# A change to a kernel

A Trainium2 kernel in raw Bass. Each change is traced through the code before it is run; then its result is given, and at the end why.

## The inputs

From the reference program:

~~~python
D_MODEL = 1024
BATCH = 1
SEQ = 512
DEPTH = 1
D_MIX = D_MODEL
HEAD_DIM = 64
N_Q_HEADS = 8
N_KV_HEADS = 2
Q_PER_KV = N_Q_HEADS // N_KV_HEADS
D_ATTN = N_Q_HEADS * HEAD_DIM
D_CONV = D_MIX - D_ATTN
CONV_WIDTH = 31
WINDOW = 128
BLOCK = 128
N_BUCKETS = 32
MAX_EXACT = N_BUCKETS // 2
MAX_DISTANCE = 128
D_FF = int(math.ceil(8 * D_MODEL / 3 / 256) * 256)
EPS = 1e-6
D_Q = N_Q_HEADS * HEAD_DIM
D_KV = N_KV_HEADS * HEAD_DIM
D_IN = D_Q + 2 * D_KV + 2 * D_CONV
A_GROUPS = 4
A_GROUP_DIM = 128
A_WIDTH = A_GROUPS * A_GROUP_DIM
CHUNK = 128
N_HEADS = 4
HEAD_DIM_2 = 128
B_WIDTH = N_HEADS * HEAD_DIM_2
KV_LATENT = 256
ROT_DIM = HEAD_DIM_2 // 4
IDX_HEADS = 4
IDX_DIM = 64
IDX_ROT = IDX_DIM // 4
TOPK_MAX = 256
Q_BLOCK = 128
ROPE_THETA = 500000.0
N_BRANCHES = 2
PEER_HEADS = 8
PEER_KEY_DIM = 256
PEER_HALF = PEER_KEY_DIM // 2
N_KEYS = 128
N_EXPERTS = N_KEYS * N_KEYS
PEER_TOPK = 16
PEER_BLOCK = 128
IN_WIDTH = sum(SPLITS)
_drawn_inputs = setup_inputs
def setup_inputs(seed=0):
    out = dict(first_inputs(seed))
    for name, value in second_inputs(seed + 1).items():
        if name != "x":
            out[name + "_2"] = value
    return out
def setup_inputs(seed=0):
    import zlib
    import numpy as np
    out = dict(_drawn_inputs(seed))
    spreads = {}
    factors = {'conv_ln_b': 3.159,
     'attn_sinks': 7.174,
     'norm1_g_2': 5.615,
     'v_norm_g_2': 25.198,
     'v_norm_b_2': 24.584,
     'spatial_b_2': 2.785,
     'kv_norm_g_2': 8.0,
     'q_norm_g_2': 8.0,
     'k_norm_g_2': 8.0,
     'norm2_g_2': 56.396}
    for name, (base, spread) in spreads.items():
        noise = np.random.default_rng([zlib.crc32(name.encode()), seed]).standard_normal(out[name].shape)
        drawn = base * np.exp(spread * noise) if base else spread * noise
        out[name] = __import__('jax').numpy.asarray(drawn.astype(out[name].dtype))
    for name, factor in factors.items():
        out[name] = (out[name] * factor).astype(out[name].dtype)
    return out
~~~

## The kernel

This version passes the check below. Parts that the changes do not touch are left out, as marked.

~~~python
import math
from contextlib import ExitStack
import numpy as np
import concourse.bass as bass
from concourse import mybir
F32 = mybir.dt.float32
F32R = mybir.dt.float32r
I32 = mybir.dt.int32
U32 = mybir.dt.uint32
ALU = mybir.AluOpType
ACT = mybir.ActivationFunctionType
AX_X = mybir.AxisListType.X
P = 128
T = 512
NT = T // P
D = 1024
KD = D // P
EPS = 1e-6
NEG = -1e30
TAKEN = -3e38
HD = 64
NH = 8
WIN = 128
BUCKETS = 32
TAPS = 31
CC = 4
FF = 2816
KF = FF // P
SKEW = 3 * P
# ... lines 30 to 64 left out
SCATTERS = [0, 2, 1, 2, 1, 2, 2, 1, 2, 1, 2]
# ... lines 66 to 84 left out
    after = min(slot, GATE_UPS) + max(min(slot, ups) - GATE_UPS, 0)
# ... lines 86 to 88 left out
    heads, part = divmod(row, len(SCATTERS))
    return min(heads * SEL + sum(SCATTERS[:part]), HS)
def slot_after_row(row):
    return next(n for n in range(3 * NEXP) if rows_until(n) > row)
# ... lines 93 to 106 left out
def block_pair_kernel(nc, A, onehot_rows, inv_freq, out):
    ctx = ExitStack()
    with ctx:
        def sb(name, shape, dt=F32, scope=ctx):
            return scope.enter_context(nc.sbuf_tensor(name, shape, dt))
        sems = {}
        def s(name):
            if name not in sems:
                sems[name] = ctx.enter_context(nc.semaphore(name))
            return sems[name]
# ... lines 117 to 120 left out
        def wait_full(eng, key):
            n = number[key]
            eng.wait_ge(s(f"full{n % 8}"), n // 8 + 1)
            return banks[n % 8]
        def wait_read(eng, key):
            n = number[key]
            eng.wait_ge(s(f"free{n % 8}"), n // 8 + 1)
        def frees(key):
            return s(f"free{number[key] % 8}")
        units = []
        unit_at = {}
        def unit(key, k, n, parts):
            unit_at[key] = len(units)
            units.append((k, n, parts))
        def chunked(w):
# ... lines 136 to 148 stand in the diff
            rows_unit("wo", A["w_out"], 0, i)
        for c in range(2):
            unit(("pw", c), CC, 2 * P, [(0, A["w_conv_pw"][c])])
# ... lines 152 to 186 left out
        def heads_of(i, per):
            first = (i % 2) * (NH // 2) + (i // 2) * per
# ... lines 189 to 192 left out
        ident = sb("ident", [P, P])
        ones = sb("ones", [P, P])
        eps = sb("eps", [P, 1])
        vec = sb("vec", [P, 64])
# ... lines 197 to 203 stand in the diff
        XL = sb("XL", [P, KD, T], F32R)
        with ExitStack() as under:
# ... lines 206 to 209 left out
        rt = sb("rt", [P, T])
# ... lines 211 to 214 left out
        rstd = sb("rstd", [P, T])
# ... lines 216 to 227 left out
        vec_col, at = {}, 0
# ... lines 229 to 231 left out
        NV = at
        def vcol(name, c):
            return vec[:, vec_col[name] + c:vec_col[name] + c + 1]
        with ExitStack() as sc:
            hpad = sb("hpad", [P, CC, TAPS - 1 + T], F32, sc)
            cacc = sb("cacc", [P, CC, T], F32, sc)
            sg = sb("sg", [P, 2, T], F32, sc)
            kk = sb("kk", [P, T], F32, sc)
            vT = sb("vT", [P, T], F32, sc)
            v1 = sb("v1", [P, NT, P], F32, sc)
            q1 = sb("q1", [P, 4, T], F32, sc)
            biasT = sb("biasT", [P, NH, 2 * P], F32, sc)
            sc1 = sb("sc1", [P, 2, NH, 2 * P], F32, sc)
            pT1 = sb("pT1", [P, NH, 2, P], F32, sc)
# ... lines 246 to 259 stand in the diff
        conv_out = fH[:, 9:21, :]
# ... lines 261 to 300 left out
        half_sum, row_sum, half_mean, y_root, y_rec, h_sum, h_root, h_rec = (rst[:, i, :] for i in range(8))
# ... lines 302 to 355 left out
        gate_cells = gd.rearrange("x p (t a) -> (x p t) a", a=1)
# ... lines 357 to 365 stand in the diff
            elif u in NORM_LOWS:
                eng.wait_ge(s("w_norm"), NORM_LOWS.index(u) + 1)
            elif u < LOW_BY_DVE:
                eng.wait_ge(s("w_lo"), sum(n not in BESIDE_TAPS and n not in NORM_LOWS for n in range(u + 1)))
# ... lines 370 to 373 left out
        def _(pe):
            taken = [0]
            def take(*key):
                n = taken[0]
                taken[0] += 1
                number[key] = n
                if n >= 8:
                    pe.wait_ge(s(f"free{n % 8}"), n // 8)
                return banks[n % 8]
            def full(last, *key):
                last.then_inc(s(f"full{number[key] % 8}"), 1)
# ... lines 385 to 390 left out
            def unit_views(key):
                u = unit_at[key]
                k, n, _ = units[u]
# ... lines 394 to 405 left out
            def tile(unit_key, key, tokens=T, **kw):
                out = take(*key)
                full(project(unit_key, out[:, 0:tokens], tokens=tokens, **kw), *key)
            def square_sum():
                for k in range(CC):
# ... lines 411 to 413 left out
                    if k < CC - 1:
                        mm.then_inc(s("squares_used"), 1)
                    else:
# ... lines 417 to 423 stand in the diff
                        for i, t in enumerate(tiles_of(half)):
                            at, c = (2 * j + i) * P, 2 * pair + j
                            mm = pe.transpose(out[:, at:at + P], yN[:, t, c * P:(c + 1) * P], ident[:, :])
                    full(mm, "xt", n, half, pair)
            def by_halves(n, keys, between=None):
                outs = {}
                def part(i, half):
                    unit_key, key = keys[i]
# ... lines 432 to 440 left out
                    if half == 1:
                        full(mm, *key)
                turned(n, 0)
                if between:
# ... lines 445 to 451 stand in the diff
            def rows_part(name, h, i, outs, xs, last, made, tokens=range(NT), begins=True, ready=None):
# ... lines 453 to 478 left out
            def prepare():
                pe.wait_ge(s("ident_made"), 2)
                pe.wait_ge(s("ones_made"), 2)
# ... lines 482 to 498 stand in the diff
                    tile(("q", c), ("q", c))
                    if c == 0:
                        wait_read(pe, ("vT", 0))
                        out = take("v", 0)
# ... lines 503 to 508 stand in the diff
                        wait_read(pe, key)
# ... lines 510 to 512 left out
                for i in range(NH // per):
                    out = take("sc", b, i)
                    for j in range(per):
                        h = heads_of(i, per).start + j
                        half = half_of(h)
# ... lines 518 to 524 stand in the diff
                    out = take("pT", b, i)
                    for j in range(2):
                        for kt in kts:
                            w = (kt if b else 0) * P
# ... lines 529 to 534 stand in the diff
                        wait_read(pe, ("pT", b, h // 2))
# ... lines 536 to 540 left out
            def last_chunk_taps(g):
                w0, w1 = TAP_GROUPS[g]
                out = take("cv", g)
# ... lines 544 to 561 stand in the diff
                out = take("cmean", 0)
                take("ss", 1)
                for c in range(CC):
                    if c < CC - 1:
                        pe.wait_ge(s("conv_done"), c + 1)
# ... lines 567 to 576 left out
                for c in range(2):
                    for j in range(2):
                        out = take("pw", 2 * c + j)
                        mm = project(("pw", c), out[:, :], col=j * P, x0=4,
                                     ready=("conv_lo", 0) if c == j == 0 else None)
# ... lines 582 to 588 left out
                    tile(("wg", c), ("fg", c))
# ... lines 590 to 790 left out
                        tile(("wq", hp), ("q2", hp))
# ... lines 792 to 855 left out
        def _(sp):
            def stream(u):
                k, n, parts = units[u]
                if u >= NR:
                    wait_low(sp, u - NR)
# ... lines 861 to 884 stand in the diff
                             allow_slow_non_contiguous=True).then_inc(s("pos_landed"), 16)
                sp.dma_start(invb[:, :], inv_freq.partition_broadcast(P)).then_inc(s("pos_landed"), 16)
                for j, w in enumerate(("w_uk_2", "w_uv_2")):
                    sp.dma_start(wukv[:, :, j * P:(j + 1) * P], chunked(A[w][0])).then_inc(s("wukv_landed"), 16)
                sp.dma_start(gkv[:, :], A["kv_norm_g_2"].partition_broadcast(P)).then_inc(s("gains_landed"), 16)
                sp.dma_start(gqk[:, 0, :], A["q_norm_g_2"].partition_broadcast(P)).then_inc(s("gains_landed"), 16)
                sp.dma_start(gqk[:, 1, :], A["k_norm_g_2"].partition_broadcast(P)).then_inc(s("gains_landed"), 16)
                sp.dma_start(gvb[:, 0, :], A["v_norm_g_2"].partition_broadcast(P)).then_inc(s("gains_landed"), 16)
                sp.dma_start(gvb[:, 1, :], A["v_norm_b_2"].partition_broadcast(P)).then_inc(s("gains_landed"), 16)
                sp.dma_start(bsb[:, :, :], A["spatial_b_2"].partition_broadcast(P)).then_inc(s("gains_landed"), 16)
# ... lines 895 to 898 left out
            def load_weighing(x):
# ... lines 900 to 904 left out
                if x >= NAG:
                    sp.dma_start(gr[:, x % NAG, :], gd[x]).then_inc(
# ... lines 907 to 912 stand in the diff
                    wait_full(sp, ("cv", NT - 1))
                    sp.dma_start(gain_row, A["mix_post_row"].partition_broadcast(P)).then_inc(s("post_row_landed"), 16)
                if u >= unit_at[("wg", 4)] and (u - unit_at[("wg", 4)]) % 4 == 0 and u < unit_at[("wg", 4)] + 4 * (NEXP // ZBLOCKS):
# ... lines 916 to 918 left out
                    sp.dma_start(gd[x:x + 2 * ZBLOCKS, :, half * ZRUN:(half + 1) * ZRUN].rearrange("x p t -> p x t"),
                                 zeros[:, :].unsqueeze(1).to_broadcast([P, 2 * ZBLOCKS, ZRUN])).then_inc(
# ... lines 921 to 955 left out
        def _(pool):
# ... lines 957 to 1013 left out
        def _(act):
# ... lines 1015 to 1035 left out
            def root_table():
                act.activation(unread[:, rooted[0]:rooted[0] + 1], eps[:, 0:1], ACT.Sqrt)
                rooted[0] += 1
# ... lines 1039 to 1044 left out
            def row_root(j, t):
                act.wait_ge(s("rows_squared"), 8 * j + 4 + t + 1)
                act.wait_ge(s("half_means"), j + 1)
                act.activation(y_root[:, t:t + 1], row_sum[:, t:t + 1], ACT.Sqrt, bias=half_mean[:, t:t + 1],
                               scale=1.0 / D).then_inc(s("y_roots"), 1)
            def norm_root(n, t):
# ... lines 1051 to 1055 left out
                else:
                    act.wait_ge(s(f"x_landed{t}"), 16)
                act.activation(junk, hN[:, t, :], ACT.Square, accum_out=h_sum[:, t:t + 1]).then_inc(s("norm_squared"), 1)
                act.wait_ge(s("norm_squared"), n * NT + t + 1)
                act.activation(h_root[:, t:t + 1], h_sum[:, t:t + 1], ACT.Sqrt, bias=eps[:, 0:1],
                               scale=1.0 / D).then_inc(s("norm_roots"), 1)
            def high_half(n, half, gain, chunks=range(KD)):
                tok = half_of_tokens(half)
                for c in chunks:
                    src = wait_full(act, ("xt", n, half, c // 2))
                    at = c % 2 * HALF
# ... lines 1067 to 1105 stand in the diff
                    if w >= len(tap_diag):
                        g = next(n for n, (w0, w1) in enumerate(TAP_GROUPS) if w0 <= w - len(tap_diag) < w1)
                        wait_full(act, ("cv", g))
                    at = w * CC + CC - 1
                    act.activation(tap_diag[w % len(tap_diag)], ident[:, :], ACT.Copy,
# ... lines 1111 to 1117 stand in the diff
                    for h in range(NH):
# ... lines 1119 to 1125 stand in the diff
                        if b and i == 0:
                            wait_full(act, ("o", b - 1))
# ... lines 1128 to 1133 stand in the diff
            def conv_tail():
                cast_to(("wo", 0, 1), 0)
# ... lines 1136 to 1140 left out
                for c in range(CC):
                    act.wait_ge(s("ln_scaled"), c + 1)
                    act.activation(cacc[:, c, :], cacc[:, c, :], ACT.Silu, bias=vcol("ln_b", c)).then_inc(s("conv_silu"), 1)
# ... lines 1144 to 1285 left out
                def exps(b):
                    act.wait_ge(s("amax"), b + 1)
                    for h in range(4):
                        last = act.activation(att[b][:, h, :], att[b][:, h, :], ACT.Exp, bias=amax[b % 2][:, h:h + 1],
                                              accum_out=ansum[b % 2][:, h:h + 1])
                    last.then_inc(s("exps2"), 1)
# ... lines 1292 to 1442 left out
        def _(dve):
            links = [0]
            def link(ins):
                links[0] += 1
                ins.then_inc(s("dve_link"), 1)
                dve.wait_ge(s("dve_link"), links[0])
            def step(ins):
                ins.then_inc(s("dve_link"), 1)
                links[0] += 1
                return links[0]
# ... lines 1453 to 1455 left out
            def scale_rows(n, t):
                dve.wait_ge(s("norm_roots"), n * NT + t + 1)
                link(dve.reciprocal(h_rec[:, t:t + 1], h_root[:, t:t + 1]))
                dve.tensor_scalar(yN[:, t, :], hN[:, t, :], h_rec[:, t:t + 1], None, ALU.mult).then_inc(s("rows_scaled"), 1)
# ... lines 1460 to 1466 stand in the diff
                                                    in1=XH[:, c, tok].bitcast(F32), op0=ALU.mult, op1=ALU.subtract)
                    if c % 2:
                        made.then_inc(frees(("xt", n, half, c // 2)), 1)
# ... lines 1470 to 1482 left out
            def rows_and_norm(j, gain):
# ... lines 1484 to 1492 left out
                for t in range(NT):
# ... lines 1494 to 1498 left out
                    if t:
                        scale_rows(n, t - 1)
                low_half(n, 0, gain, range(KD // 2))
# ... lines 1502 to 1508 stand in the diff
                at = hN[:, t, h * 512:h * 512 + 512]
# ... lines 1510 to 1569 stand in the diff
                    w = P if b == 0 else 2 * P
                    per = 512 // w
                    st = st1[:, b % 2]
                    for i in range(NH // per):
                        src = wait_full(dve, ("sc", b, i))
                        if b >= 2 and i == 0:
# ... lines 1576 to 1583 stand in the diff
                    link(dve.tensor_tensor(st[:, 0, :], st[:, 0, :], sinkb[:, :], ALU.max))
                    dve.tensor_scalar(st[:, 1, :], st[:, 0, :], -1.0, None, ALU.mult)
                    dve.tensor_tensor(st[:, 3, :], sinkb[:, :], st[:, 0, :], ALU.subtract).then_inc(s("sink_gap"), 1)
                def normalise(b):
                    w = P if b == 0 else 2 * P
                    st = st1[:, b % 2]
                    dve.wait_ge(s("exps"), b + 1)
                    link(dve.tensor_tensor(st[:, 5, :], st[:, 2, :], st[:, 4, :], ALU.add))
                    link(dve.reciprocal(st[:, 6, :], st[:, 5, :]))
# ... lines 1593 to 1599 stand in the diff
                    dve.tensor_tensor(XL[:, 0:4, to], src[:, :].rearrange("p (c q) -> p c q", c=4),
                                      XH[:, 0:4, to].bitcast(F32), ALU.subtract).then_inc(frees(("o", b)), 1)
                def last_chunk(g):
                    src = wait_full(dve, ("cv", g))
                    at = cacc[:, CC - 1, :]
                    if g == 0:
                        done = dve.tensor_scalar(at, src[:, :], vcol("dw_b", CC - 1), None, ALU.add)
                    else:
                        wait_read(dve, ("cv", g - 1))
# ... lines 1609 to 1624 stand in the diff
                wait_read(dve, ("cmean", 0))
                for c in range(CC):
                    dve.tensor_tensor(cacc[:, c, :], cacc[:, c, :], cln[:, 0, :], ALU.subtract).then_inc(s("centred"), 1)
                inverse_root(1)
                for c in range(CC):
                    dve.scalar_tensor_tensor(out=cacc[:, c, :], in0=cacc[:, c, :], scalar=vcol("ln_g", c),
                                             in1=rstd[:, :], op0=ALU.mult, op1=ALU.mult).then_inc(s("ln_scaled"), 1)
# ... lines 1632 to 1642 left out
            def feed_forward():
                def low(c):
                    dve.wait_ge(s("f_hi"), c + 1)
                    dve.tensor_tensor(fL[:, c, :], ff[:, c % 2, :], fH[:, c, :].bitcast(F32), ALU.subtract).then_inc(
                        s("f_lo"), 1)
# ... lines 1648 to 1826 left out
                def gated(name, c):
                    at = c if name == "wa" else KD + c
                    wait_read(dve, ("gt", at))
                    src = wait_full(dve, (name, c))
                    dve.tensor_tensor(gt[:, at, :], src[:, :], gt[:, at, :], ALU.mult).then_inc(frees((name, c)), 1)
                def low(c):
                    dve.wait_ge(s("merged_hi"), c + 1)
                    dve.tensor_tensor(XL[:, c, :], gt[:, c, :], XH[:, c, :].bitcast(F32), ALU.subtract).then_inc(
                        s("merged_lo"), 1)
# ... lines 1836 to 1870 left out
            def choose_experts():
# ... lines 1872 to 1878 left out
                def best_of_sums(h):
# ... lines 1880 to 1883 left out
                    made = [step(dve.tensor_tensor(
# ... lines 1885 to 1993 left out
            def low(u, made=s("w_low")):
                if u >= len(units):
                    return
                k, n, _ = units[u]
                dve.wait_ge(s("w_hi"), u + 1)
                if u >= NW:
                    dve.wait_ge(s("w_begun"), u - NW + 2)
                dve.tensor_tensor(WL[:, u % NW, 0:k * n], wraw[:, u % NR, 0:k * n],
                                  WH[:, u % NW, 0:k * n].bitcast(F32), ALU.subtract).then_inc(made, 1)
# ... lines 2003 to 2023 left out
            def gate_matrices():
                def hots_of(x):
                    for four in fours_of(x):
# ... lines 2027 to 2033 left out
                        dve.tensor_tensor(hots[:, q, 0, :, :], hots[:, q, 0, :, :],
                                          gcol[:, tok].unsqueeze(2).to_broadcast([P, TOK4, P]), ALU.mult).then_inc(
# ... lines 2036 to 2040 left out
                low(LOW_BY_DVE + 1)
                for row in range(EARLY):
# ... lines 2043 to 2050 stand in the diff
            def weigh(x):
                dve.wait_ge(s(f"ag_landed{x % NAG}"), sum(32 if NAG <= n < SENT else 16 for n in range(x % NAG, x + 1, NAG)))
# ... lines 2053 to 2070 left out
            def down():
# ... lines 2072 to 2078 left out
                for i in range(2 * NTD):
                    src = wait_full(dve, ("y2", i // 2, i % 2))
                    cols = slice(i % 2 * 512, i % 2 * 512 + 512)
# ... lines 2082 to 2088 stand in the diff
            rows_and_norm(1, "norm1")
            second_projections()
# ... lines 2091 to 2096 left out
def kernel(**inputs):
# ... lines 2098 to 2105 left out
    laid = {name: _np.asarray(value) for name, value in inputs.items()}
# ... lines 2107 to 2112 left out
        laid[name] = tiles(laid[name])
    for name in ("w_out", "w_down"):
        laid[name] = tiles(laid[name], 512)
# ... lines 2116 to 2118 left out
        laid[name] = tiles(laid[name][0], 2 * P)
# ... lines 2120 to 2124 left out
    laid["w_in_2_gates"] = tiles(w2[:, 2116:])
    laid["norm2_row"] = laid["norm2_g_2"].reshape(1, D)
# ... lines 2127 to 2132 stand in the diff
    columns = [laid.pop(name).reshape(-1, P) for name in
# ... lines 2134 to 2139 left out
    for name, value in list(laid.items()) + [("onehot_rows", onehot), ("inv_freq", inv)]:
# ... lines 2141 to 2147 left out
~~~

## The check

Each version is built for the chip and then run in the instruction-level simulator with its race detector on. The run must end, and the outputs must be finite and agree with the reference within bounds. A version can fail by a data race, a semaphore race, a deadlock, NaN or inf, wrong values, a read of memory that it has not written, or a refusal by the build. The simulator fills memory that was never written with NaN and refuses most reads of bytes that still belong to an earlier tile. The race detector takes semaphore waits and drains, with what follows from them, as order. Queue order serves between TensorE's matmuls and transposes, except in the row-tile case below; on another engine it does not order a compute instruction's write after an earlier compute instruction's read, whatever the distance. It also counts as data races, when nothing orders them, two engines on one PSUM bank and 32-partition quadrant, reads included; two matmuls from different row tiles of one tiling mode into one bank and quadrant; and two Pool instructions in which different Q7 cores both read or both write the same 16 partitions, the cores being counted from each operand's start partition. A wait on an engine's compute instruction covers its earlier compute instructions. Most reads of SBUF or PSUM bytes last written under another tensor's name are refused, padding included.

## Change 1, to the kernel above

~~~diff
--- before.py
+++ after.py
@@ -136,13 +136,20 @@
             return w.rearrange("(k p) n -> p k n", p=P)
         win = A["w_in"]
         QT = NH * HD // P
-        for c in range(CC):
-            for name, first in (("cg", QT + 2 + CC), ("ca", QT + 2)):
-                unit((name, c), KD, P, [(0, win[first + c])])
-        unit(("kk", 0), KD, P, [(0, win[QT])])
-        unit(("v", 0), KD, P, [(0, win[QT + 1])])
+        def mixing(name, first, c):
+            unit((name, c), KD, P, [(0, win[first + c])])
+        gates_at, values_at = QT + 2 + CC, QT + 2
+        for c in range(2):
+            mixing("cg", gates_at, c)
+            mixing("ca", values_at, c)
+        mixing("kk", QT, 0)
+        mixing("v", QT + 1, 0)
         for c in range(4):
-            unit(("q", c), KD, P, [(0, win[c])])
+            mixing("q", 0, c)
+        for name, first in (("cg", gates_at), ("ca", values_at)):
+            for c in range(2, CC):
+                mixing(name, first, c)
+        XT_BY_ACT = (0, 2)
         def rows_unit(name, w, h, i):
             unit((name, h, i), 2, 512, [(0, w[h][:, 2 * i:2 * i + 2, :])])
         for i in range(2):
@@ -197,7 +204,8 @@
         taps = sb("taps", [P, P])
         hN = sb("hN", [P, NT, D])
         rst = sb("rst", [P, 8, NT])
-        unread = sb("unread", [P, 5])
+        unread = sb("unread", [P, 6])
+        rq = sb("rq", [P, NT])
         XH = sb("XH", [P, KD, T], F32R)
         with ExitStack() as under:
             o_sb = sb("o_sb", [P, NTD, D], F32, under)
@@ -246,14 +254,13 @@
             sinkb = sb("sinkb", [P, NH], F32, sc)
             st1 = sb("st1", [P, 2, 8, NH], F32, sc)
             relb = sb("relb", [BUCKETS + 1, NH], F32, sc)
-            relbB = sb("relbB", [BUCKETS + 1, NH, P], F32, sc)
             oneh = sb("oneh", [BUCKETS + 1, SKEW], F32, sc)
             cln = sb("cln", [P, 2, T], F32, sc)
         tap_diag = [tile[:, a, m * P:(m + 1) * P] for tile in (xn, cln) for a in range(2) for m in range(4)]
-        diags_plan = [3, 3, 2, 2, 2, 2, 2, 8, 7]
+        diags_plan = [3, 3, 3, 3, 4, 8, 7]
         TAP_GROUPS = [(0, 8), (8, 16), (16, 24), (24, TAPS)]
-        brow = sc1[:, :, :, :].rearrange("p a h n -> p (a h n)")[:, 0:NH * SKEW].rearrange("p (h n) -> p h n", h=NH)
-        skew_dram = nc.dram_tensor("skew_rows", (P, NH, SKEW), F32).ap()
+        brow = sc1[:, :, :, :].rearrange("p a h n -> p (a h n)")[0:NH, 0:SKEW]
+        skew_dram = nc.dram_tensor("skew_rows", (NH, P, SKEW), F32).ap()
         with ExitStack() as sc:
             fH = sb("fH", [P, KF, T], F32R, sc)
             fL = sb("fL", [P, KF, T], F32R, sc)
@@ -357,9 +364,9 @@
         u_rows = A["peer_u_rows"]
         v_rows = A["peer_v_2"].rearrange("x p a d -> (x p) (a d)")
         LOW_BY_DVE = unit_at[("u", FIRST_GATE_UP)]
-        NORM_LOWS = [1] + [unit_at[key] + j for key in (("wg", 0), ("ci", 0), ("wq", 0)) for j in (1, 2)]
-        BESIDE_TAPS = range(unit_at[("cg", 2)], unit_at[("q", 3)] + 1)
-        TAPS_PER_LOW = 6
+        NORM_LOWS = [unit_at[key] + j for key in (("wg", 0), ("ci", 0), ("wq", 0)) for j in (1, 2)]
+        BESIDE_TAPS = range(unit_at[("ca", CC - 1)] + 1)
+        TAPS_PER_UNIT = 5
         def wait_low(eng, u):
             if u in BESIDE_TAPS:
                 eng.wait_ge(s("w_beside"), u - BESIDE_TAPS.start + 1)
@@ -417,7 +424,7 @@
                         full(mm, "ss", 1)
             def turned(n, half):
                 for t in tiles_of(half):
-                    pe.wait_ge(s("rows_scaled"), n * NT + t + 1)
+                    pe.wait_ge(s("rows_scaled"), (n - 1) * NT + t + 1)
                 for pair in range(KD // 2):
                     out = take("xt", n, half, pair)
                     for j in range(2):
@@ -445,7 +452,7 @@
                     between()
                 for i in range(len(keys)):
                     part(i, 0)
-                    if i == (0 if n else 1):
+                    if i == 0:
                         turned(n, 1)
                 for i in range(len(keys)):
                     part(i, 1)
@@ -482,17 +489,21 @@
                 for at in range(WARM):
                     pe.transpose(banks[7][:, at % 4 * P:(at % 4 + 1) * P], ident[:, :], ident[:, :])
             def bias_rows():
-                pe.wait_ge(s("relb_spread"), 1)
-                for h in range(NH):
-                    out = take("brow", h)
-                    full(pe.matmul(out[:, 0:SKEW], relbB[:, h, :], oneh[:, :], start=True, stop=True), "brow", h)
+                pe.wait_ge(s("relb_padded"), 1)
+                pe.wait_ge(s("relb_landed"), 32)
+                out = take("brow")
+                full(pe.matmul(out[0:NH, 0:SKEW], relb[:, :], oneh[:, :], start=True, stop=True), "brow")
+            def spread_roots():
+                pe.wait_ge(s("diag_made"), NT)
+                out = take("spread")
+                full(pe.matmul(out[:, :], ones[:, :], rt[:, :], start=True, stop=True), "spread")
             def first_projections():
-                by_halves(0, [(key, key) for key in (("cg", 0), ("ca", 0), ("cg", 1))])
+                tile(("cg", 0), ("cg", 0), ready=("x_split", 0))
+                tile(("ca", 0), ("ca", 0))
+                tile(("cg", 1), ("cg", 1))
+                spread_roots()
+                tile(("ca", 1), ("ca", 1))
                 bias_rows()
-                tile(("ca", 1), ("ca", 1))
-                for c in range(2, CC):
-                    tile(("cg", c), ("cg", c))
-                    tile(("ca", c), ("ca", c))
                 tile(("kk", 0), ("kk", 0))
                 tile(("v", 0), ("vT", 0))
                 for c in range(4):
@@ -503,6 +514,8 @@
                         for t in range(NT):
                             mm = pe.transpose(out[:, t * P:(t + 1) * P], vT[:, t * P:(t + 1) * P], ident[:, :])
                         full(mm, "v", 0)
+                for c in range(2, CC):
+                    tile(("cg", c), ("cg", c))
             def scores(b):
                 if b == 0:
                     for key in (("kk", 0), ("v", 0)) + tuple(("q", c) for c in range(4)):
@@ -518,7 +531,7 @@
                         mm = pe.matmul(out[:, j * w:(j + 1) * w], q1[half, h % 4, b * P:(b + 1) * P],
                                        kk[half, k0:k0 + w], start=True, stop=True)
                     full(mm, "sc", b, i)
-            def weighted_values(b):
+            def probs_turned(b):
                 kts = [1] if b == 0 else [0, 1]
                 pe.wait_ge(s("probs"), b + 1)
                 for i in range(NH // 2):
@@ -529,6 +542,8 @@
                             mm = pe.transpose(out[:, (2 * j + kt) * P:(2 * j + kt + 1) * P],
                                               sc1[:, b % 2, 2 * i + j, w:w + P], ident[:, :])
                     full(mm, "pT", b, i)
+            def weighted_values(b):
+                kts = [1] if b == 0 else [0, 1]
                 out = take("o", b)
                 for h in range(NH):
                     if h % 2 == 0:
@@ -544,18 +559,24 @@
                 for w in range(w0, w1):
                     pe.wait_ge(s("diags_made"), w + 1)
                     if w == 0:
-                        wait_read(pe, ("ca", CC - 1))
+                        pe.wait_ge(s("gated"), 2 * CC)
                     mm = pe.matmul(out[:, :], tap_diag[w % len(tap_diag)], hpad[:, CC - 1, w:w + T], start=w == w0,
                                    stop=w == w1 - 1)
                 full(mm, "cv", g)
             def attention():
                 scores(0)
                 scores(1)
+                for c in range(2, CC):
+                    tile(("ca", c), ("ca", c))
                 for b in range(NT):
-                    last_chunk_taps(b)
+                    probs_turned(b)
                     if b + 2 < NT:
                         scores(b + 2)
-                    weighted_values(b)
+                        weighted_values(b)
+                        last_chunk_taps(b)
+                    else:
+                        last_chunk_taps(b)
+                        weighted_values(b)
             def mixed(i):
                 return (XH, XL) if i < 2 else (conv_out[:, 0:KD, :], conv_out[:, 4:4 + KD, :])
             def conv_tail(mix):
@@ -861,24 +882,28 @@
                 for col, src in parts:
                     dst = wraw[:, u % NR, 0:k * n].rearrange("p (k n) -> p k n", k=k)[:, :, col:col + src.shape[2]]
                     sp.dma_start(dst, src).then_inc(s(f"w_landed{u % NR}"), 16)
-            for c in range(NT):
-                sp.dma_start(hN[:, c, :], A["x"][:, c, :]).then_inc(s(f"x_landed{c}"), 16)
-                if c == 1:
-                    sp.dma_start(vec[:, 0:NV], A["columns"]).then_inc(s("columns_landed"), 16)
-                    sp.dma_start(taps[:, 0:TAPS * CC], A["conv_dw"]).then_inc(s("columns_landed"), 16)
-                    stream(0)
+            stream(0)
+            for c in range(KD):
+                if c not in XT_BY_ACT:
+                    sp.dma_start(y[:, c, :], A["x_t"][:, c, :]).then_inc(s(f"xt_landed{c}"), 16)
+            stream(1)
+            for t in range(NT):
+                sp.dma_start(hN[:, t, :], A["x"][:, t, :]).then_inc(s(f"x_landed{t}"), 16)
+                if t == 1:
+                    stream(2)
+            sp.dma_start(taps[:, 0:TAPS * CC], A["conv_dw"]).then_inc(s("taps_landed"), 16)
             sp.dma_start(relb[0:BUCKETS, :], A["rel_bias"]).then_inc(s("relb_landed"), 16)
             sp.dma_start(oneh[:, :], onehot_rows).then_inc(s("relb_landed"), 16)
             sp.dma_start(sinkb[:, :], A["attn_sinks"].rearrange("(a h) -> a h", a=1).partition_broadcast(P)).then_inc(
                 s("sinks_landed"), 16)
-            for u in range(1, 6):
+            for u in range(3, 6):
                 stream(u)
-            for h in range(NH):
-                wait_read(sp, ("brow", h))
-            sp.dma_start(skew_dram, brow[:, :, :]).then_inc(s("skew_out"), 16)
-            sp.wait_ge(s("skew_out"), 16)
-            back = bass.AP(skew_dram.tensor, P - 1, [[NH * SKEW - 1, P], [SKEW, NH], [1, 2 * P]])
-            sp.dma_start(biasT[:, :, :], back).then_inc(s("bias_landed"), 16)
+            wait_read(sp, ("brow",))
+            sp.dma_start(skew_dram, brow.unsqueeze(1).to_broadcast([NH, P, SKEW])).then_inc(s("skew_out"), 16)
+            def bias_back():
+                sp.wait_ge(s("skew_out"), 16)
+                back = bass.AP(skew_dram.tensor, P - 1, [[SKEW - 1, P], [P * SKEW, NH], [1, 2 * P]])
+                sp.dma_start(biasT[:, :, :], back).then_inc(s("bias_landed"), 16)
             def second_inputs():
                 wait_full(sp, ("rows", 1, 1, NT - 1))
                 sp.dma_start(posi[:, :], A["positions_2"].rearrange("a (t p) -> p (a t)", p=P),
@@ -907,6 +932,8 @@
                         s(f"ag_landed{x % NAG}"), 16)
             for u in range(6, unit_at[("u", 0)]):
                 stream(u)
+                if u == unit_at[("q", 2)]:
+                    bias_back()
                 if u == unit_at[("ci", 0)] + 2:
                     second_inputs()
                 if u == unit_at[("wo", 0, 2)]:
@@ -1067,39 +1094,56 @@
                     act.activation(XH[:, c, tok], src[:, at:at + HALF], ACT.Copy, scale=vcol(gain, c)).then_inc(
                         s("x_hi"), 1)
             def prepare():
+                act.dma_start(vec[:, 0:NV], A["columns"]).then_inc(s("columns_landed"), 16)
+                for c in XT_BY_ACT:
+                    act.dma_start(y[:, c, :], A["x_t"][:, c, :]).then_inc(s(f"xt_landed{c}"), 16)
                 act.wait_ge(s("ones_made"), 2)
                 root_table()
+                act.wait_ge(s("columns_landed"), 16)
+                for c in range(KD):
+                    act.wait_ge(s(f"xt_landed{c}"), 16)
+                    act.activation(XH[:, c, :], y[:, c, :], ACT.Copy, scale=vcol("mix_pre", c)).then_inc(s("xt_hi"), 1)
+                    if c == 0:
+                        cast_to(0)
+                cast_to(1)
                 norm_root(0, 0)
-                act.wait_ge(s("columns_landed"), 32)
                 norm_root(0, 1)
-                cast_to(0)
-                high_half(0, 0, "mix_pre")
-                cast_to(1)
+                cast_to(2)
                 norm_root(0, 2)
                 norm_root(0, 3)
-                cast_to(2)
-                high_half(0, 1, "mix_pre")
+            def spread_roots():
+                src = wait_full(act, ("spread",))
+                act.activation(rstd[:, :], src[:, :], ACT.Copy).then_inc(frees(("spread",)), 1)
             def bias_rows():
-                for h in range(NH):
-                    src = wait_full(act, ("brow", h))
-                    act.activation(brow[:, h, :], src[:, 0:SKEW], ACT.Copy).then_inc(frees(("brow", h)), 1)
+                src = wait_full(act, ("brow",))
+                act.activation(brow, src[0:NH, 0:SKEW], ACT.Copy).then_inc(frees(("brow",)), 1)
+            def sigmoid(c):
+                wait_read(act, ("cg", c))
+                act.activation(sg[:, c % 2, :], sg[:, c % 2, :], ACT.Sigmoid).then_inc(s("sigmoids"), 1)
             def first_projections():
-                for c in range(CC):
-                    cast_to(("cg", c))
-                    src = wait_full(act, ("cg", c))
-                    if c >= 2:
-                        wait_read(act, ("ca", c - 2))
-                    act.activation(sg[:, c % 2, :], src[:, :], ACT.Sigmoid).then_inc(frees(("cg", c)), 1)
-                    if c == 1:
-                        bias_rows()
-                    cast_to(("ca", c))
-                for key, dst in [(("kk", 0), kk[:, :]), (("vT", 0), vT[:, :]), (("q", 0), q1[:, 0, :]),
-                                 (("v", 0), v1[:, :, :].rearrange("p t n -> p (t n)"))] + [
-                                     (("q", c), q1[:, c, :]) for c in range(1, 4)]:
-                    cast_to(("v", 0) if key == ("vT", 0) else ("q", 1) if key == ("v", 0) else key)
+                cast_to(("ca", 0))
+                cast_to(("cg", 1))
+                spread_roots()
+                sigmoid(0)
+                cast_to(("ca", 1))
+                sigmoid(1)
+                bias_rows()
+                cast_to(("kk", 0))
+                act.wait_ge(s("taps_landed"), 16)
+                for key, dst in [(("vT", 0), vT[:, :])] + [(("q", c), q1[:, c, :]) for c in range(4)]:
+                    cast_to(("v", 0) if key == ("vT", 0) else key)
                     src = wait_full(act, key)
                     act.activation(dst, src[:, :], ACT.Copy).then_inc(frees(key), 1)
                     last_chunk_diags()
+                    if key == ("q", 0):
+                        src = wait_full(act, ("v", 0))
+                        for t in range(NT):
+                            last = act.activation(v1[:, t, :], src[:, t * P:(t + 1) * P], ACT.Copy,
+                                                  scale=h_rec[:, t:t + 1])
+                        last.then_inc(frees(("v", 0)), 1)
+                for c in range(2, CC):
+                    cast_to(("cg", c))
+                    sigmoid(c)
             diags, stages = [0], iter(diags_plan)
             def last_chunk_diags():
                 for w in range(diags[0], diags[0] + next(stages, 0)):
@@ -1111,7 +1155,7 @@
                                    scale=taps[:, at:at + 1]).then_inc(s("diags_made"), 1)
                     diags[0] = w + 1
             def attention():
-                for b in range(NT):
+                def exps(b):
                     w = P if b == 0 else 2 * P
                     st = st1[:, b % 2]
                     act.wait_ge(s("sink_gap"), b + 1)
@@ -1119,7 +1163,14 @@
                         act.activation(sc1[:, b % 2, h, 0:w], sc1[:, b % 2, h, 0:w], ACT.Exp, bias=st[:, 1, h:h + 1],
                                        accum_out=st[:, 2, h:h + 1])
                     act.activation(st[:, 4, :], st[:, 3, :], ACT.Exp).then_inc(s("exps"), 1)
-                    last_chunk_diags()
+                    if b == NT - 1:
+                        root_table()
+                    if b < 2:
+                        cast_to(("ca", 2 + b))
+                exps(0)
+                for b in range(NT):
+                    if b + 1 < NT:
+                        exps(b + 1)
                     for i in range(NH // 2):
                         src = wait_full(act, ("pT", b, i))
                         kt0 = 1 if b == 0 else 0
@@ -1128,6 +1179,8 @@
                         act.activation(pT1[:, 2 * i:2 * i + 2, kt0:2, :],
                                        src[:, :].rearrange("p (h t q) -> p h t q", h=2, t=2)[:, :, kt0:2, :],
                                        ACT.Copy).then_inc(frees(("pT", b, i)), 1)
+                    if b < 2:
+                        last_chunk_diags()
                     src = wait_full(act, ("o", b))
                     act.activation(XH[:, 0:4, b * P:(b + 1) * P], src[:, :].rearrange("p (c q) -> p c q", c=4),
                                    ACT.Copy).then_inc(s("att_hi"), 1)
@@ -1460,7 +1513,7 @@
             def low_half(n, half, gain, chunks=range(KD)):
                 tok = half_of_tokens(half)
                 for c in chunks:
-                    dve.wait_ge(s("x_hi"), (2 * n + half) * KD + c // 2 * 2 + 2)
+                    dve.wait_ge(s("x_hi"), (2 * (n - 1) + half) * KD + c // 2 * 2 + 2)
                     src = wait_full(dve, ("xt", n, half, c // 2))
                     at = c % 2 * HALF
                     made = dve.scalar_tensor_tensor(out=XL[:, c, tok], in0=src[:, at:at + HALF], scalar=vcol(gain, c),
@@ -1502,7 +1555,7 @@
                 scale_rows(n, NT - 1)
                 low_half(n, 0, gain, range(KD // 2, KD))
                 for j in range(2):
-                    low(NORM_LOWS[2 * (n - 1) + j + 1], s("w_norm"))
+                    low(NORM_LOWS[2 * (n - 1) + j], s("w_norm"))
                 low_half(n, 1, gain)
             def add_directly(h, t):
                 src = wait_full(dve, ("rows", 2, h, t))
@@ -1510,60 +1563,90 @@
                 dve.tensor_tensor(at, at, src[:, :], ALU.add).then_inc(frees(("rows", 2, h, t)), 1)
             def prepare():
                 dve.memset(hpad[:, :, 0:TAPS - 1], 0.0)
-                dve.memset(relb[BUCKETS:BUCKETS + 1, :], NEG).then_inc(s("dve_link"), 1)
+                dve.memset(relb[BUCKETS:BUCKETS + 1, :], NEG).then_inc(s("relb_padded"), 1)
+                low(0, s("w_beside"))
+                dve.wait_ge(s("columns_landed"), 16)
+                for c in range(KD):
+                    dve.wait_ge(s("xt_hi"), c + 1)
+                    dve.scalar_tensor_tensor(out=XL[:, c, :], in0=y[:, c, :], scalar=vcol("mix_pre", c),
+                                             in1=XH[:, c, :].bitcast(F32), op0=ALU.mult, op1=ALU.subtract).then_inc(
+                                                 s("x_split"), 1)
+                low(1, s("w_beside"))
+                low(2, s("w_beside"))
+                dve.wait_ge(s("norm_roots"), NT)
+                dve.wait_ge(s("ident_made"), 2)
+                link(dve.reciprocal(h_rec, h_root))
+                for t in range(NT):
+                    dve.tensor_scalar(rt[:, t * P:(t + 1) * P], ident[:, :], h_rec[:, t:t + 1], None, ALU.mult).then_inc(
+                        s("diag_made"), 1)
+                dve.tensor_scalar(rq[:, :], h_rec, HD ** -0.5, None, ALU.mult).then_inc(s("dve_link"), 1)
                 links[0] += 1
-                dve.wait_ge(s("dve_link"), links[0])
-                dve.wait_ge(s("columns_landed"), 32)
-                dve.wait_ge(s("ident_made"), 2)
-                scale_rows(0, 0)
-                scale_rows(0, 1)
-                low_half(0, 0, "mix_pre")
-                low(NORM_LOWS[0], s("w_norm"))
-                scale_rows(0, 2)
-                scale_rows(0, 3)
-                low_half(0, 1, "mix_pre")
-                dve.wait_ge(s("relb_landed"), 32)
-                dve.tensor_copy(relbB[:, :, :], relb[:, :].unsqueeze(2).to_broadcast([BUCKETS + 1, NH, P])).then_inc(
-                    s("relb_spread"), 1)
+                low(3, s("w_beside"))
+            def gate(c):
+                src = wait_full(dve, ("cg", c))
+                if c == 0:
+                    wait_read(dve, ("spread",))
+                if c >= 2:
+                    dve.wait_ge(s("gated"), 2 * c - 2)
+                dve.tensor_tensor(sg[:, c % 2, :], src[:, :], rstd[:, :], ALU.mult).then_inc(frees(("cg", c)), 1)
+            def value(c):
+                src = wait_full(dve, ("ca", c))
+                at = hpad[:, c, TAPS - 1:]
+                dve.tensor_tensor(at, src[:, :], rstd[:, :], ALU.mult).then_inc(frees(("ca", c)), 1)
+            def gated(c):
+                wait_read(dve, ("ca", c))
+                dve.wait_ge(s("sigmoids"), c + 1)
+                at = hpad[:, c, TAPS - 1:]
+                dve.tensor_tensor(at, at, sg[:, c % 2, :], ALU.mult).then_inc(s("gated"), 2)
+            before = {}
+            def tap(c, w):
+                if w == 0:
+                    dve.wait_ge(s("gated"), 2 * c + 2)
+                    if c == 0:
+                        dve.wait_ge(s("taps_landed"), 16)
+                    before[c] = step(dve.tensor_scalar(cacc[:, c, :], hpad[:, c, 0:T], taps[:, c:c + 1],
+                                                       vcol("dw_b", c), ALU.mult, ALU.add))
+                    return
+                dve.wait_ge(s("dve_link"), before[c])
+                done = dve.scalar_tensor_tensor(out=cacc[:, c, :], in0=hpad[:, c, w:w + T],
+                                                scalar=taps[:, w * CC + c:w * CC + c + 1],
+                                                in1=cacc[:, c, :], op0=ALU.mult, op1=ALU.add)
+                if w < TAPS - 1:
+                    before[c] = step(done)
+                else:
+                    done.then_inc(s("conv_done"), 1)
             def convolution():
-                def gated(c):
-                    wait_read(dve, ("cg", c))
-                    src = wait_full(dve, ("ca", c))
-                    dve.tensor_tensor(hpad[:, c, TAPS - 1:], src[:, :], sg[:, c % 2, :], ALU.mult).then_inc(
-                        frees(("ca", c)), 1)
-                before, tapped, beside = {}, [0], iter(BESIDE_TAPS)
-                def tap(c, w):
-                    tapped[0] += 1
-                    if tapped[0] % TAPS_PER_LOW == 0:
-                        low(next(beside, len(units)), s("w_beside"))
-                    if w == 0:
-                        gated(c)
-                        wait_read(dve, ("ca", c))
-                        before[c] = step(dve.tensor_scalar(cacc[:, c, :], hpad[:, c, 0:T], taps[:, c:c + 1],
-                                                           vcol("dw_b", c), ALU.mult, ALU.add))
-                        return
-                    dve.wait_ge(s("dve_link"), before[c])
-                    done = dve.scalar_tensor_tensor(out=cacc[:, c, :], in0=hpad[:, c, w:w + T],
-                                                    scalar=taps[:, w * CC + c:w * CC + c + 1],
-                                                    in1=cacc[:, c, :], op0=ALU.mult, op1=ALU.add)
-                    if w < TAPS - 1:
-                        before[c] = step(done)
-                    else:
-                        done.then_inc(s("conv_done"), 1)
-                alone = TAPS // 2
-                for w in range(alone):
-                    tap(0, w)
-                for c in range(CC - 2):
-                    for w in range(alone, TAPS):
+                alone = 2 * TAPS_PER_UNIT - 3
+                order = [(0, w) for w in range(alone)]
+                for w in range(TAPS):
+                    order += [(0, w + alone)] if w + alone < TAPS else []
+                    order += [(1, w)]
+                order += [(2, w) for w in range(TAPS)]
+                left = iter(order)
+                def some(n):
+                    for c, w in [pair for _, pair in zip(range(n), left)]:
                         tap(c, w)
-                        if w - alone < alone:
-                            tap(c + 1, w - alone)
-                        if c == CC - 3 and w == alone:
-                            gated(CC - 1)
-                for u in beside:
+                gate(0)
+                value(0)
+                low(4, s("w_beside"))
+                gated(0)
+                some(TAPS_PER_UNIT - 3)
+                gate(1)
+                low(5, s("w_beside"))
+                some(TAPS_PER_UNIT - 1)
+                value(1)
+                gated(1)
+                low(6, s("w_beside"))
+                some(TAPS_PER_UNIT - 2)
+                src = wait_full(dve, ("kk", 0))
+                dve.tensor_tensor(kk[:, :], src[:, :], rstd[:, :], ALU.mult).then_inc(frees(("kk", 0)), 1)
+                for u in range(7, 14):
                     low(u, s("w_beside"))
-                return lambda w: tap(CC - 2, w), range(alone, TAPS)
-            def attention(tap, taps_left):
+                    some(TAPS_PER_UNIT)
+                    if u >= 12:
+                        gate(u - 10)
+                return some
+            def attention(some):
                 dve.wait_ge(s("bias_landed"), 16)
                 dve.wait_ge(s("sinks_landed"), 16)
                 def logits(b):
@@ -1576,8 +1659,8 @@
                             wait_full(dve, ("pT", b - 2, 3))
                         heads = heads_of(i, per)
                         dve.scalar_tensor_tensor(out=sc1[:, b % 2, heads, 0:w],
-                                                 in0=src[:, :].rearrange("p (j w) -> p j w", w=w), scalar=HD ** -0.5,
-                                                 in1=biasT[:, heads, 2 * P - w:2 * P],
+                                                 in0=src[:, :].rearrange("p (j w) -> p j w", w=w),
+                                                 scalar=rq[:, b:b + 1], in1=biasT[:, heads, 2 * P - w:2 * P],
                                                  op0=ALU.mult, op1=ALU.add).then_inc(frees(("sc", b, i)), 1)
                     wait_read(dve, ("sc", b, NH // per - 1))
                     link(dve.tensor_reduce(st[:, 0, :], sc1[:, b % 2, :, 0:w], AX_X, ALU.max))
@@ -1593,7 +1676,7 @@
                     pr = sc1[:, b % 2, :, 0:w]
                     dve.tensor_tensor(pr, pr, st[:, 6, :].unsqueeze(2).to_broadcast([P, NH, w]), ALU.mult).then_inc(
                         s("probs"), 1)
-                def low(b):
+                def att_low(b):
                     dve.wait_ge(s("att_hi"), b + 1)
                     src = wait_full(dve, ("o", b))
                     to = slice(b * P, (b + 1) * P)
@@ -1609,16 +1692,31 @@
                         done = dve.tensor_tensor(at, at, src[:, :], ALU.add)
                     done.then_inc(frees(("cv", g)), 1)
                 logits(0)
-                for b in range(NT):
-                    if b + 1 < NT:
-                        logits(b + 1)
-                    normalise(b)
-                    for w in taps_left[b * len(taps_left) // NT:(b + 1) * len(taps_left) // NT]:
-                        tap(w)
-                    last_chunk(b)
-                    if b:
-                        low(b - 1)
-                low(NT - 1)
+                some(3)
+                logits(1)
+                normalise(0)
+                value(2)
+                gated(2)
+                some(3)
+                value(3)
+                gated(3)
+                logits(2)
+                normalise(1)
+                some(5)
+                last_chunk(0)
+                logits(3)
+                normalise(2)
+                some(8)
+                att_low(0)
+                some(6)
+                att_low(1)
+                last_chunk(1)
+                normalise(3)
+                some(CC * TAPS)
+                last_chunk(2)
+                att_low(2)
+                last_chunk(3)
+                att_low(3)
             def conv_tail():
                 src = wait_full(dve, ("cmean", 0))
                 dve.tensor_scalar(cln[:, 0, :], src[:, :], 1.0 / (CC * P), None, ALU.mult).then_inc(frees(("cmean", 0)), 1)
@@ -2043,8 +2141,8 @@
                     use_row(row)
                 for x in range(FIRST_GATE_UP, NEXP):
                     hots_of(x + 1)
+                    low(unit_at[("u", x)] + 2)
                     use_rows(x - FIRST_GATE_UP)
-                    low(unit_at[("u", x)] + 2)
                 for x in range(2):
                     weigh(x)
                 low_weighed(0)
@@ -2082,7 +2180,7 @@
                     dve.tensor_tensor(o_sb[:, i // 2, cols], src[:, :], hN[:, i // 2, cols], ALU.add).then_inc(
                         frees(("y2", i // 2, i % 2)), 1)
             prepare()
-            attention(*convolution())
+            attention(convolution())
             conv_tail()
             rows_and_norm(0, "ffn_pre")
             feed_forward()
@@ -2127,6 +2225,7 @@
     laid["peer_u_rows"] = laid["peer_u_2"][0]
     laid["peer_u_2"] = laid["peer_u_2"][0].reshape(NEXP, P, KD, P).transpose(0, 3, 2, 1)
     laid["peer_v_2"] = laid["peer_v_2"][0].reshape(NEXP, P, 1, D)
+    laid["x_t"] = laid["x"][0].reshape(T, KD, P).transpose(2, 1, 0)
     laid["x"] = laid["x"][0].reshape(NT, P, D).transpose(1, 0, 2)
     laid["mix_post_row"] = laid.pop("mix_post_g").reshape(1, D)
     laid["ffn_post_row"] = laid.pop("ffn_post_g").reshape(1, D)
~~~

### Trace

**Step 1, the hunks in order.**
- Units: the order becomes cg0, ca0, cg1, ca1, kk, v, q0..q3, cg2, cg3, ca2, ca3, numbered 0 to 13.
- Buffers: `unread` grows to 6 columns, `rq` is new, and `relbB` goes. `brow` becomes 8 partitions of `sc1`, `skew_dram` is relaid, and `diags_plan` changes.
- Constants: `NORM_LOWS` loses its first entry, and `BESIDE_TAPS` becomes 0..13.
- PE: the n = 0 transposes go, so `rows_scaled` and `x_hi` bases move to n - 1. One `brow` bank and one `spread` bank appear. `probs_turned` is split from `weighted_values`, and ca2 and ca3 move behind `scores(1)`.
- SP: `x_t` loads into `y`, and `bias_back` moves after the q2 stream.
- ACT: makes the split of x^T, an in-place sigmoid and scaled v1; `exps` runs one block ahead.
- DVE: `gate`/`value`/`gated`, a `some(n)` tap queue, and a hand-written attention order.
- The gate-matrix `low` moves before `use_rows`; the host adds `x_t`.

**Step 2, lows against `w_beside`.** Does DVE make 14 lows in order? `low(0)`, `low(1)`, `low(2)`, `low(3)` stand in `prepare`; 4, 5, 6 are in `convolution`; `for u in range(7, 14)` adds the rest. `wait_low` asks for u + 1, at most 14. The count agrees.

**Step 3, diagonals.** The plan 3+3+3+3+4 is made in the five key trips, giving 16 tiles, all of `tap_diag`. Then 8 follow at b = 0 and 7 at b = 1, ending at 31 = TAPS. Diagonals 16..23 wait for ("cv", 0), and 24..30 for ("cv", 1). ACT does these before it waits for o(b). On PE cv0 follows o0 without needing ACT's read of o0, so the trip at b = 0 closes.

**Step 4, bias rows.** The matmul has stationary `relb` [33, 8] and moving `oneh` [33, 384], with output on 8 partitions and 384 columns, within one bank. PE waits for `relb_padded` and `relb_landed` 32. For the return pattern, head h and partition p start at P - 1 + p(SKEW - 1) + h·P·SKEW, which is row p, column 127 - p of head h. The last element read is column 127 + 255 = 382 for p = 0, inside 384. `logits(0)` overwrites `sc1` only after `bias_landed`, which follows `skew_out`. This holds.

**Step 5, the row scaling.** `rt` holds diag(h_rec) per token block; ones times it spreads 1/rms over all partitions, and `rstd` is its copy. cg and ca are scaled by it before sigmoid and product. The token scale of q goes in through `rq[:, b:b + 1]`, where partitions are query tokens; kk is scaled by columns, and v by `h_rec[:, t:t + 1]` with tokens on partitions. The algebra holds. `gated` adds 2 per chunk, matched by `2 * c + 2`, `2 * c - 2` and `2 * CC`.

**Step 6, PSUM bank turns.** `take` gives number n the bank n % 8 and waits for `free{n % 8}` to reach n // 8, so every take needs the release of the take eight before it. The takes in order are:
- cg0 0, ca0 1, cg1 2, spread 3, ca1 4, brow 5, kk 6, vT 7
- q0 8, v 9, q1 10, q2 11, q3 12, cg2 13, cg3 14
- sc(0,·) 15-16 (w = 128, per = 4), sc(1,·) 17-20 (w = 256, per = 2)
- ca2 21, ca3 22, pT(0,·) 23-26, sc(2,·) 27-30, o0 31, cv0 32
- pT(1,·) 33-36, sc(3,·) 37-40, o1 41, cv1 42

Early turns: ca2 at 21 needs cg2 (13), released by `gate(2)` before attention. ca3 at 22 needs cg3, released by `gate(3)`. Both close.

**Step 7, block 2.** sc(2,2) at 29 needs ca2 (21), and sc(2,3) at 30 needs ca3 (22). DVE calls `value(2)` and `value(3)` before `logits(2)`, and these need only their fulls. sc(2,0) and sc(2,1) need 19 and 20, released in `logits(1)`. o0 at 31 needs pT(0,0), released by ACT. cv0 at 32 needs pT(0,1), also ACT. `gated` reaches 8 before `logits(2)`. No cycle so far.

**Step 8, block 3: can PE fill every bank that `logits(3)` awaits?** At b = 1 PE runs `probs_turned(1)`, then `scores(3)`. sc(3,0) at 37 needs 29, and sc(3,1) at 38 needs 30; both are released by `logits(2)`. sc(3,2) at 39 is bank 7 and waits for `free7` to reach 4. The four releases are for 7, 15, 23 and 31, the last being o0.

Who releases o0? ACT's copy reads it but increments `att_hi`: `ACT.Copy).then_inc(s("att_hi"), 1)`. The release is in DVE's `att_low`: `ALU.subtract).then_inc(frees(("o", b)), 1)`.

The DVE program now reads `last_chunk(0)`, `logits(3)`, `normalise(2)`, `some(8)`, `att_low(0)`. `logits(3)` loops over i = 0..3 with `src = wait_full(dve, ("sc", b, i))`. At i = 2 it waits for the full of take 39. PE cannot begin take 39 until `att_low(0)`, which stands later in the same DVE stream. That is a cycle: DVE waits for PE, PE waits for DVE.

**Step 9, testing that finding.** Could an offset in the numbering save it? The distance is what counts. From o0: cv0 is +1, pT(1,·) +2..+5, sc(3,·) +6..+9. So sc(3,2) is +8 whatever was taken earlier, hidden takes in the preparation included. Could `scores(3)` come after something that releases o0? `if b + 2 < NT: scores(b + 2)` precedes everything else after `probs_turned(1)`, and no other printed line increments that release.

The old schedule has the same distance (o0, cv1, four pT, then sc(3,·)). There DVE's loop at b = 1 ran `low(0)` before `logits(3)` at b = 2, so the release preceded the wait. The new hand order removed that, moving the release behind two blocks of work. ACT is no help: at b = 2 it waits in `exps(3)` for `sink_gap` 4, which DVE gives only at the end of `logits(3)`.

**Step 10, remaining places.** XH and XL columns for block 0 are overwritten only after o0 is full; PE completes its matmuls in order, so ca2 and ca3 have finished reading. `sg` reuse is guarded by `gated`. The moved `low` near `use_rows` depends on unprinted lines, but the run would stop well before it. sc(3,3) at 40 needs cv0, released by `last_chunk(0)` before `logits(3)`; that one closes.

**Step 11, weighing.** No race or unwritten read was found before the attention blocks. The cycle at sc(3,2), o0 and `att_low(0)` exists on every schedule, since it involves only program order on DVE and PE and a bank count. The forecast is a hang in block attention, with DVE inside `logits(3)` and PE at the take of sc(3,2).

Verdict before the run: it deadlocks (chance of passing: 3 in 100).

### Result

The version deadlocked.

~~~text
DeadlockException: Deadlock detected!
simulate(): machine quiescent with 46 timeline(s) still parked — deadlock:
  core 0 I-11520: parked on SemWait { wait: SyncWait { sync_type: semaphore, id: 113, ant_name: Some("full5"), wait_mode: sem_ge_imm, wait_value: Some(7), wait_reg: None }, receive_overhead_ns: 0 }
  core 0 I-13137: parked on SemWait { wait: SyncWait { sync_type: semaphore, id: 185, ant_name: Some("w_hi"), wait_mode: sem_ge_imm, wait_value: Some(17), wait_reg: None }, receive_overhead_ns: 8 }
  core 0 I-15261: parked on SemWait { wait: SyncWait { sync_type: semaphore, id: 107, ant_name: Some("full2"), wait_mode: sem_ge_imm, wait_value: Some(6), wait_reg: None }, receive_overhead_ns: 8 }
[cut]
~~~

## Trying a fix

Step 8 found it: DVE in `logits(3)` and PE at take 39 await each other. The numbers fit: `full2` 7th-bank-turn arithmetic gives 8·5+2 = 42, cv1, behind 39; `full5` 7 gives 53, cv3; `w_hi` 17 follows stalled casts. Other timelines are cut. `att_low(0)` must precede `logits(3)`.

~~~diff
--- before.py
+++ after.py
@@ -1705,8 +1705,8 @@
                 some(5)
                 last_chunk(0)
+                att_low(0)
                 logits(3)
                 normalise(2)
                 some(8)
-                att_low(0)
                 some(6)
                 att_low(1)
~~~

`att_low(0)` needs only o0 and `att_hi` 1. ACT gives that after cv0, and neither needs `logits(3)`, so take 39 gets its release. Counting on, pT(3,0) at 49 needs o1, released by `att_low(1)` before `normalise(3)`; cmean at 55 and ss at 56 need `last_chunk(2)` and `att_low(2)`, which also come in time. The remaining risk is a later fault that the hang hid, such as the moved gate-matrix `low` or bytes of `y`. Chance of passing: 77 in 100.

The patched version passed the check.

The pass confirms that `att_low(0)` before `logits(3)` cures the cycle; the patched version was not run on a chip. The hunks not run alone, such as the moved `low`, are not proven separately. DVE gives up logits and taps between ACT's copy of o0 and its own read. In the cause, "7th-bank-turn" is false: `full2` ≥ 6 is bank 2's sixth turn. Its "follows stalled casts" guesses at left-out lines.

## Why change 1 failed

The rule is in the code: `take` waits until `free{n % 8}` reaches n // 8, so each PSUM take from the ninth on needs the release of the take eight before it. Before the change PE took o0, cv1, then sc(3,·), so sc(3,2) stood four after o0 and needed pT(0,0), which ACT releases. A chip would hang too: the Trainium skill's page "Debugging Trainium Hangs" names unsatisfiable semaphore waits first among the usual causes.

The trace in hindsight. The forecast was right, and by the real cause. Step 8 decided it, and its take numbers recount correctly.

Step 9 has two false statements. "The old schedule has the same distance (o0, cv1, four pT, then sc(3,·))": the old PE code took cv1, then sc(3,·), then pT, so sc(3,2) was 4 after o0, not 8. It was not waiting on o0's release. "at b = 2 it waits in `exps(3)`": ACT stops earlier, at b = 1, on cv1.

Step 1's "makes the split of x^T" is half right: ACT writes the high part in `XH`, and DVE makes the low part in `XL`.

Step 10 left the moved `low` near `use_rows` open on unprinted lines. The failing run did not settle it; the patched version keeps that move and passes.

To carry over. When a change reorders PSUM takes on one engine and releases on another by hand, number the takes and check that the release eight before each take comes ahead of any wait for the result of that take, or of a later one, in the releasing engine's stream.
